# A change to a kernel

A Trainium2 kernel in Tile. Each change is traced through the code before it is run; then its result is given, and at the end why.

## The reference

~~~python
import numpy as np
def setup_inputs():
    B, N = 8, 2176
    return {
        "a": np.random.randn(B, N, N).astype(np.float32),
        "b": np.random.randn(B, N, N).astype(np.float32),
    }
def reference(a, b):
    prod = np.matmul(a, b)
    traces = np.diagonal(prod, axis1=1, axis2=2).sum(axis=-1)
    return traces.astype(np.float32)
import numpy as _np_drawn
_drawn = setup_inputs
def setup_inputs():
    _np_drawn.random.seed(228853995)
    return _drawn()
~~~

## The kernel

This version passes the check below.

~~~python
from contextlib import ExitStack
import concourse.bass as bass
import concourse.tile as tile
from concourse import mybir
from concourse._compat import with_exitstack
class Counted:
    def __init__(self, nc, name):
        self.sem, self.count = nc.alloc_semaphore(name), 0
    def by(self, ins, n=1):
        ins.then_inc(self.sem, n)
        self.count += n
        return self.count
@with_exitstack
def kernel_body(
    ctx: ExitStack,
    tc: tile.TileContext,
    a: bass.AP,
    b: bass.AP,
    out: bass.AP,
):
    nc = tc.nc
    P = 128
    BATCH, N, N2 = a.shape
    assert N == N2 and N % P == 0
    NT = N // P
    SIX, FIVE = 6, 5
    TWICE = 2 * SIX
    assert TWICE + FIVE == NT
    LAST = BATCH - 1
    UNEVEN, NARROW, COUNTS = 3, 736, (26, 98, 4)
    assert sum(COUNTS) == P and UNEVEN < LAST
    bf16 = mybir.dt.bfloat16
    f32 = mybir.dt.float32
    MUL, ADD = mybir.AluOpType.mult, mybir.AluOpType.add
    SLOTS = 3
    HALF = 8 * P
    const = ctx.enter_context(tc.tile_pool(name="const", bufs=1))
    big = ctx.enter_context(tc.tile_pool(name="big", bufs=1))
    psum = ctx.enter_context(tc.tile_pool(name="psum", bufs=1, space=bass.MemoryType.PSUM))
    at = big.tile([P, NT, N], bf16, tag="at")
    a_six = big.tile([P, TWICE, N], bf16, tag="a_six")
    b_six = big.tile([P, TWICE, N], bf16, tag="b_six")
    five = big.tile([P, FIVE, N], bf16, tag="five")
    identity32 = const.tile([P, P], f32, tag="identity32")
    identity16 = const.tile([P, P], bf16, tag="identity16")
    ones = const.tile([P, 1], f32, tag="ones")
    sums = const.tile([P, 2 * LAST], f32, tag="sums")
    late = const.tile([P, 8], f32, tag="late")
    diagonal = const.tile([P, P], bf16, tag="diagonal")
    result = const.tile([P, BATCH], f32, tag="result")
    slots = [psum.tile([P, 8, P], f32, tag=f"aT{k}", name=f"aT{k}") for k in range(SLOTS)]
    trace_ps = psum.tile([P, P], f32, tag="trace")
    total = psum.tile([1, 2 * LAST + 8], f32, tag="total")
    groups = [(0, SIX), (SIX * P, SIX), (TWICE * P, FIVE)]
    def tiles_of(rows, start, m):
        words = rows.bitcast(f32)
        dst = at[:, :, start:start + P * m].rearrange("q v (p r) -> q v p r", r=m)
        pairs, singles = [], []
        for first, bm in groups:
            v = first // P
            if bm % 2 == 0:
                for t in range(bm // 2):
                    pairs.append((v + 2 * t, first // 2 + t, bm // 2))
            else:
                singles += [(v + r, first + r, bm) for r in range(bm)]
        for v, c0, step in pairs:
            yield (
                [(f32, r, words[:, r, c0:c0 + step * (P - 1) + 1:step]) for r in range(m)],
                dst[:, v:v + 2, :, :],
                lambda ps: ps[:, 0:m, :].bitcast(bf16).rearrange("q r (p s) -> q s p r", s=2),
            )
        each = 16 // m
        for at0 in range(0, len(singles), each):
            some = singles[at0:at0 + each]
            yield (
                [
                    (bf16, n * m + r, rows[:, r, c0:c0 + step * (P - 1) + 1:step])
                    for n, (_, c0, step) in enumerate(some) for r in range(m)
                ],
                dst[:, some[0][0]:some[0][0] + len(some), :, :],
                lambda ps, k=len(some): ps.bitcast(bf16).rearrange("q a b -> q (a b)")[
                    :, 0:k * m * P
                ].rearrange("q (n r p) -> q n p r", r=m, p=P),
            )
    six_tiles = [
        t for g in range(2)
        for t in tiles_of(a_six[:, g * SIX:(g + 1) * SIX, :], g * SIX * P, SIX)
    ]
    five_tiles = list(tiles_of(five, TWICE * P, FIVE))
    tiles = five_tiles + six_tiles
    EACH, HEAD = len(tiles), len(five_tiles)
    SECOND = HEAD + len(six_tiles) // 2
    on_vector = [n for n in range(EACH) if n % 4 == 3]
    on_scalar = [n for n in range(EACH) if n % 4 != 3]
    def flat(t):
        return t.rearrange("p r k -> p (r k)")
    def six(src):
        return src[0:TWICE * P, :].rearrange("(g p r) k -> p g (r k)", g=2, r=SIX)
    def rows_of(src, start, m, r0, r1):
        return src[start:start + P * m, :].rearrange("(p r) k -> p (r k)", r=m)[:, r0 * N:r1 * N]
    by_twos = "p (g r) k -> p g (r k)"
    def last_b(v):
        if v < TWICE:
            return b_six[:, v, :]
        return five[:, v - TWICE, :]
    class Piece:
        def __init__(self, v0, v1, lo=0, hi=N, parts=((0, P),)):
            self.v0, self.v1, self.lo, self.hi, self.parts = v0, v1, lo, hi, parts
            t, base = (b_six, 0) if v0 < TWICE else (five, TWICE)
            start, m = next((s, m) for s, m in groups if s <= v0 * P < s + m * P)
            r0, r1 = v0 - start // P, v1 - start // P
            assert r1 <= m and (v1 - v0 == 1 or (lo, hi) == (0, N))
            self.dst = flat(t[:, v0 - base:v1 - base, :])[:, lo:hi + (v1 - v0 - 1) * N]
            src = b[LAST, start:start + P * m, :].rearrange("(p r) k -> p (r k)", r=m)
            self.src = src[:, r0 * N + lo:(r1 - 1) * N + hi]
    pieces = [
        Piece(0, 3), Piece(3, 6), Piece(6, 9), Piece(9, 12), Piece(12, 14),
        Piece(14, 15), Piece(15, 16),
        Piece(16, 17, 4 * P, N), Piece(16, 17, P, 4 * P), Piece(16, 17, 0, P),
    ]
    shares = [
        (0, N, 0), (0, N, 0), (0, N, 0), (0, N, 0), (0, 0, 6), (0, N, 0), (HALF, N, 2),
        (4 * P, 8 * P, 0), (0, 0, 0), (0, 0, 0),
    ]
    words, middle = flat(b_six[:, 0:2, :].bitcast(f32)), N // 2
    nc.scalar.dma_start(out=words, in_=rows_of(a[0], TWICE * P, FIVE, 0, 1))
    nc.scalar.copy(out=five[:, 0, :middle], in_=words[:, :middle])
    nc.vector.tensor_copy(out=five[:, 0, middle:], in_=words[:, middle:])
    with tc.tile_critical(no_gpsimd_drain=True) as section:
        def counted(name):
            return Counted(nc, name)
        d_a6, d_a5, d_b6, d_b5 = (counted(f"load_{x}") for x in ("a6", "a5", "b6", "b5"))
        d_half = [counted(f"half{g}") for g in range(2)]
        d_late = [counted(f"late{n}") for n in range(len(pieces))]
        zeros, ready = counted("zeros"), counted("ready")
        moved, made = nc.alloc_semaphore("moved"), nc.alloc_semaphore("made")
        free = [nc.alloc_semaphore(f"free{k}") for k in range(SLOTS)]
        scalar_done, vector_done = counted("scalar_done"), counted("vector_done")
        product, early, added = counted("product"), counted("early"), counted("added")
        parts, summed, resulted = counted("parts"), counted("summed"), counted("resulted")
        stored, idle = counted("stored"), nc.alloc_semaphore("idle")
        class Stay:
            def __init__(self, which):
                self.which, self.eng = which, nc.engines[which]
                self.regs = nc.alloc_registers(f"stay_{which.name}", engines=(which,))
                nc.regs_mov(self.regs, 0)
                self.head = f"stay_{which.name}_head"
                self.eng.br(self.head)
                nc.switch_bb(self.head)
            def mark(self):
                self.at = self.eng.mark_branch_hint_location()
            def end(self):
                after = f"stay_{self.which.name}_after"
                self.eng.br_lt(self.regs, 0, on_true=self.head, on_false=after).branch_hint(self.at)
                nc.switch_bb(after)
        gp = nc.gpsimd
        gp_stays = Stay(mybir.EngineType.Pool)
        gp_stays.mark()
        arrivals, b6_full = [], []
        def fetch(count, dst, src, opens=0):
            reached = count.by(gp.dma_start(out=dst, in_=src), 16)
            if opens:
                arrivals.append((count.sem, reached, opens))
        for n in range(BATCH):
            if n == 0:
                fetch(d_a5, flat(five[:, 1:FIVE, :]), rows_of(a[0], TWICE * P, FIVE, 1, FIVE), 1)
            else:
                gp.wait_ge(product.sem, 2 * n - 1)
                fetch(d_a5, flat(five), rows_of(a[n], TWICE * P, FIVE, 0, FIVE), 1)
                gp.wait_ge(made, EACH * n)
            if n < LAST:
                fetch(d_a6, a_six.rearrange(by_twos, g=2), six(a[n]), 2)
            else:
                for g in range(2):
                    fetch(
                        d_half[g], flat(a_six[:, g * SIX:(g + 1) * SIX, :]),
                        rows_of(a[n], g * SIX * P, SIX, 0, SIX), 1,
                    )
            if n == 0:
                tc.wait_critical_data_deps()
                gp.wait_ge(zeros.sem, 2)
                for t in (identity32, identity16):
                    ready.by(gp.affine_select(
                        out=t, in_=t, compare_op=mybir.AluOpType.not_equal, fill=1.0, base=0,
                        pattern=[[-1, P]], channel_multiplier=1,
                    ))
            if n < LAST:
                gp.wait_ge(made, EACH * n + HEAD)
                fetch(d_b5, flat(five), rows_of(b[n], TWICE * P, FIVE, 0, FIVE))
                if n:
                    gp.wait_ge(product.sem, 2 * n)
                dst, src = b_six.rearrange(by_twos, g=2), six(b[n])
                if n == UNEVEN:
                    cut, p0 = SIX * N - NARROW, 0
                    fetch(d_b6, dst[:, :, :cut], src[:, :, :cut])
                    for count in COUNTS:
                        p1 = p0 + count
                        fetch(d_b6, dst[p0:p1, :, cut:], src[p0:p1, :, cut:])
                        p0 = p1
                else:
                    fetch(d_b6, dst, src)
                b6_full.append(d_b6.count)
                continue
            gp.wait_ge(product.sem, 2 * n)
            for k, piece in enumerate(pieces):
                if piece.v0 == TWICE:
                    gp.wait_ge(made, EACH * n + HEAD)
                for p0, p1 in piece.parts:
                    fetch(d_late[k], piece.dst[p0:p1], piece.src[p0:p1])
        for _ in range(20):
            gp.sem_inc(idle)
        gp.drain()
        sp = nc.sync
        for sem, reached, opens in arrivals:
            sp.wait_ge(sem, reached)
            sp.sem_inc(moved, opens)
        pe = nc.tensor
        pe_stays = Stay(mybir.EngineType.PE)
        pe.wait_ge(ready.sem, 3)
        for k in range(SLOTS):
            pe.sem_inc(free[k])
        with pe.Fori(0, BATCH):
            for n, (moves, _, _) in enumerate(tiles):
                if n in (0, HEAD, SECOND):
                    pe.wait_ge(moved, 1).then_inc(moved, -1)
                ps = slots[n % SLOTS]
                pe.wait_ge(free[n % SLOTS], 1).then_inc(free[n % SLOTS], -1)
                for dtype, place, src in moves:
                    if dtype == f32:
                        last = pe.transpose(ps[:, place, :], src, identity32)
                    else:
                        ps16 = ps.bitcast(bf16).rearrange("q a b -> q (a b)")
                        last = pe.transpose(ps16[:, place * P:(place + 1) * P], src, identity16)
                last.then_inc(made, 1)
        pe_stays.mark()
        pe.wait_ge(product.sem, 2 * LAST)
        early.by(pe.matmul(total[:, 0:2 * LAST], ones, sums, start=True, stop=True))
        pe.wait_ge(scalar_done.sem, BATCH)
        pe.wait_ge(vector_done.sem, BATCH)
        work = []
        for k, (piece, (lo, hi, more)) in enumerate(zip(pieces, shares)):
            mine = []
            for v in range(piece.v0, piece.v1):
                row = last_b(v)
                for c in range(piece.lo, piece.hi, P):
                    if not lo <= c < hi:
                        mine.append((k, at[:, v, c:c + P], row[:, c:c + P]))
            work += mine
            if more:
                x = at[:, piece.v1 - 1, :]
                work += [(k, x[:, 0:P], x[:, 0:4 * P])] * more
        waited, real = -1, [w for w in work if w[2].shape[-1] == P]
        for w in work:
            k, x, y = w
            if k != waited:
                pe.wait_ge(d_late[k].sem, d_late[k].count)
                waited = k
            if y.shape[-1] == P:
                ins = pe.matmul(trace_ps, x, y, start=w is real[0], stop=w is real[-1])
            else:
                pe.matmul(slots[0][:, 0:4, :], x, y, start=True, stop=True)
        added.by(ins)
        act = nc.scalar
        act_stays = Stay(mybir.EngineType.Activation)
        act_stays.mark()
        for n in range(BATCH):
            for t in on_scalar:
                _, dst, view = tiles[t]
                if t == on_scalar[0] and n:
                    act.wait_ge(product.sem, 2 * n)
                act.wait_ge(made, EACH * n + t + 1)
                ins = act.copy(out=dst, in_=view(slots[t % SLOTS]))
                if t != on_scalar[-1]:
                    ins.then_inc(free[t % SLOTS], 1)
                else:
                    scalar_done.by(ins)
        dve = nc.vector
        dve_stays = Stay(mybir.EngineType.DVE)
        dve_stays.mark()
        ready.by(dve.memset(ones, 1.0))
        for t in (identity32, identity16):
            zeros.by(dve.memset(t, 0.0))
        def multiply_reduce(x, y, acc, out=None):
            return dve.tensor_tensor_reduce(
                out=x if out is None else out, in0=x, in1=y, scale=1.0, scalar=0.0,
                op0=MUL, op1=ADD, accum_out=acc,
            )
        for n in range(BATCH):
            for t in on_vector:
                _, dst, view = tiles[t]
                if t == on_vector[0] and n:
                    dve.wait_ge(product.sem, 2 * n)
                dve.wait_ge(made, EACH * n + t + 1)
                ins = dve.tensor_copy(out=dst, in_=view(slots[t % SLOTS]))
                if t != on_vector[-1]:
                    ins.then_inc(free[t % SLOTS], 1)
                else:
                    vector_done.by(ins)
            dve.wait_ge(vector_done.sem, n + 1).then_inc(free[on_vector[-1] % SLOTS], 1)
            dve.wait_ge(scalar_done.sem, n + 1).then_inc(free[on_scalar[-1] % SLOTS], 1)
            if n == LAST:
                continue
            for k, (load, full, t, v0) in enumerate((
                (d_b5, 16 * (n + 1), five, TWICE), (d_b6, b6_full[n], b_six, 0),
            )):
                dve.wait_ge(load.sem, full)
                product.by(multiply_reduce(
                    flat(at[:, v0:v0 + t.shape[1], :]), flat(t), sums[:, 2 * n + k:2 * n + k + 1],
                ))
        dve.wait_ge(early.sem, 1)
        dve.reduce_sum(
            out=result[:1, 0:LAST],
            in_=total[:, 0:2 * LAST].rearrange("o (b n) -> o b n", n=2),
            axis=mybir.AxisListType.X,
        )
        cols = 0
        for k, (piece, (lo, hi, _)) in enumerate(zip(pieces, shares)):
            if hi > lo:
                dve.wait_ge(d_late[k].sem, d_late[k].count)
                t, base = (b_six, 0) if piece.v0 < TWICE else (five, TWICE)
                if piece.v1 - piece.v0 > 1:
                    x = flat(at[:, piece.v0:piece.v1, :])
                    y = flat(t[:, piece.v0 - base:piece.v1 - base, :])
                else:
                    x, y = at[:, piece.v0, lo:hi], last_b(piece.v0)[:, lo:hi]
                parts.by(multiply_reduce(x, y, late[:, cols:cols + 1]))
                cols += 1
        dve.wait_ge(added.sem, 1)
        parts.by(multiply_reduce(identity32, trace_ps, late[:, cols:cols + 1], out=diagonal))
        cols += 1
        pe.wait_ge(parts.sem, cols)
        summed.by(pe.matmul(
            total[:, 2 * LAST:2 * LAST + cols], ones, late[:, :cols], start=True, stop=True,
        ))
        pe_stays.end()
        dve.wait_ge(summed.sem, 1)
        resulted.by(dve.reduce_sum(
            out=result[:1, LAST:], in_=total[:, 2 * LAST:2 * LAST + cols],
            axis=mybir.AxisListType.X,
        ))
        dve_stays.end()
        act.wait_ge(resulted.sem, 1)
        stored.by(act.dma_start(
            out=out.rearrange("(a b) -> a b", a=1), in_=result[:1, :],
        ), 16)
        act_stays.end()
        gp.wait_ge(resulted.sem, 1)
        gp_stays.end()
    landed = gp.to_reg(16)
    awaited = gp.wait_ge(stored.sem, landed).then_inc(stored.sem, 1)
    tc.add_manual_dep(
        awaited.ins, section.name,
        mybir.DependencyInfo(mybir.DependencyClass.NoSync, mybir.DependencyReason.DATA),
    )
_INS = ['a', 'b']
_OUTS = [((8,), 'float32')]
def kernel(**inputs):
    import numpy as _np
    import concourse.bacc as _bacc
    import concourse.tile as _tile
    from concourse import mybir as _mybir
    from concourse.bass_utils import run_bass_kernel_spmd as _run
    nc = _bacc.Bacc("TRN2", target_bir_lowering=False, num_devices=1)
    arrays, args = {}, []
    for name in _INS:
        a = _np.ascontiguousarray(inputs[name])
        if a.dtype.kind in "iu":
            a = a.astype(_np.int64)
        arrays[f"in_{name}_dram"] = a
        args.append(nc.dram_tensor(f"in_{name}_dram", a.shape, _mybir.dt.from_np(a.dtype), kind="ExternalInput").ap())
    for i, (shape, dtype) in enumerate(_OUTS):
        dt = _mybir.dt.from_np(_np.dtype(dtype))
        args.append(nc.dram_tensor(f"out_{i}_dram", shape, dt, kind="ExternalOutput").ap())
    with _tile.TileContext(nc) as tc:
        kernel_body(tc, *args)
    r = _run(nc, [arrays], core_ids=[0])
    got = tuple(r.results[0][f"out_{i}_dram"] for i in range(len(_OUTS)))
    return got[0]
~~~

## The check

Each version is built for the chip and then run in the instruction-level simulator with its race detector on. The run must end, and the outputs must be finite and agree with the reference within bounds. A version can fail by a data race, a semaphore race, a deadlock, NaN or inf, wrong values, a read of memory that it has not written, or a refusal by the build. The simulator fills memory that was never written with NaN and refuses most reads of bytes that still belong to an earlier tile. Tile gives a tile its slot at its first write; tiles of one tag take their slots in the order in which the code first writes them, while other ready work may be reordered; a deadlock over slots is found when the kernel is built.

## Change 1, to the kernel above

~~~diff
--- before.py
+++ after.py
@@ -27,7 +27,7 @@
     TWICE = 2 * SIX
     assert TWICE + FIVE == NT
     LAST = BATCH - 1
-    UNEVEN, NARROW, COUNTS = 3, 736, (26, 98, 4)
+    UNEVEN, NARROW, COUNTS = 3, 480, (20, 4, 104)
     assert sum(COUNTS) == P and UNEVEN < LAST
     bf16 = mybir.dt.bfloat16
     f32 = mybir.dt.float32
@@ -249,10 +249,14 @@
             if more:
                 x = at[:, piece.v1 - 1, :]
                 work += [(k, x[:, 0:P], x[:, 0:4 * P])] * more
+        LEAVE = 7
         waited, real = -1, [w for w in work if w[2].shape[-1] == P]
         for w in work:
             k, x, y = w
             if k != waited:
+                if k == LEAVE:
+                    pe.wait_ge(d_late[k].sem, 1)
+                    pe_stays.end()
                 pe.wait_ge(d_late[k].sem, d_late[k].count)
                 waited = k
             if y.shape[-1] == P:
@@ -332,7 +336,6 @@
         summed.by(pe.matmul(
             total[:, 2 * LAST:2 * LAST + cols], ones, late[:, :cols], start=True, stop=True,
         ))
-        pe_stays.end()
         dve.wait_ge(summed.sem, 1)
         resulted.by(dve.reduce_sum(
             out=result[:1, LAST:], in_=total[:, 2 * LAST:2 * LAST + cols],
~~~

### Trace

1. The diff, hunk by hunk.
- Hunk 1: `NARROW` 736 → 480, `COUNTS` (26, 98, 4) → (20, 4, 104). This touches the batch-3 loads into `b_six`, the semaphore `d_b6` and `b6_full[3]`.
- Hunk 2: `LEAVE = 7`. At the first `work` item of piece 7 it adds `pe.wait_ge(d_late[7].sem, 1)` and `pe_stays.end()`, ahead of the existing wait for `d_late[7].count`.
- Hunk 3: `pe_stays.end()` is removed from after the `summed` matmul. It carries a branch and a block switch, and no semaphore wait.

2. Hunk 1, shapes. 20 + 4 + 104 = 128, so the assert holds. `cut = 6*2176 - 480 = 12576`. The partition ranges 0:20, 20:24 and 24:128 cover columns 12576:13056 of both groups. Together with `dst[:, :, :cut]`, every byte of `b_six` is written once. The destination runs are 480 × 2 = 960 bytes. The DMAs cast fp32 to bf16 and are issued from `gp`, the engine that is allowed to cast.

3. Hunk 1, counts. Each `fetch` adds 16, and the number of DMAs is unchanged.
- `b6_full` = 16, 32, 48, then 48 + 4 × 16 = 112 for n = 3, then 128, 144, 160.
- Can `dve.wait_ge(load.sem, full)` at 112 pass early? The four DMAs of batch 3 share `d_b6`, but 112 is the full total with all four.
- Batch 4's `d_b6` fetch stands behind `gp.wait_ge(product.sem, 8)`. `product` reaches 8 only from the multiply that follows the 112 wait, so no foreign increment can fill the count.
- The Trainium skill, "DMA: Bandwidth & Descriptors", states that on the software path all 16 engines post their +1 whatever the shape. Partition counts of 20, 4 and 104 therefore still give 16 each.

4. Hunk 2, does `k == 7` occur in `work`? Piece 7 is `Piece(16, 17, 4*P, N)` with share (512, 1024, 0). `c` runs 512, 640, …, 2048. The values 512 to 896 go to DVE, and 1024 to 2048 (nine items) go to `mine`. So `LEAVE` fires exactly once, and `pe_stays.end()` is still called once.

5. The branch. `regs` is set to 0 by `regs_mov`, and `br_lt(self.regs, 0, ...)` tests 0 < 0. That is false, so PE falls to `stay_PE_after`. `self.at` was set by `pe_stays.mark()` right after the `Fori`, which is still before the new `end()`.

6. Emission order. `end()` calls `nc.switch_bb(after)`. Before the change the order was Pool head, PE head, Activation head, DVE head, PE after, DVE after, and so on. Now it is PE head, PE after, Activation head, DVE head. The PE instructions `pe.wait_ge(parts.sem, cols)` and the `summed` matmul are written while the DVE head is the current block, both before and after the change. PE reaches them in program order after `added.by(ins)`. The block handling of the builder is not printed, so no verdict rests on it.

7. The `trace_ps` group across the branch. `start` is on `real[0]` (piece 4, since shares 0 to 3 cover 0..N) and `stop` is on piece 9's item. The filler matmuls with `start=True` go to `slots[0]`, a different tile. A not-taken branch issues no matmul, so the written-bits of the `trace` bank stay set.

8. The new wait `pe.wait_ge(d_late[7].sem, 1)`. What increments that semaphore?
- `parts=((0, P),)` gives one `fetch`, so there is one DMA with `then_inc(sem, 16)` and `d_late[7].count` = 16.
- The same skill page states that the 16 arrive as separate +1 writes from engines that finish independently. Only the full count means the data has landed.
- The value 1 is therefore met by whichever of the sixteen engines posts first.
- Every other wait on a DMA semaphore here names a full total: `reached` in `arrivals`, `16*(n+1)` for `d_b5`, `b6_full[n]`, `d_late[k].count`, and `landed` = 16. This is the first wait on a fraction of one DMA's increment.

9. Does it expose data? Between the wait for 1 and the wait for 16 there is only the branch. `pe.wait_ge(d_late[k].sem, d_late[k].count)` still precedes the read of `five[:, 4, 1024:1152]`, so the matmul reads landed bytes and no data race follows.

10. Can it hang? Piece 7's fetch depends on `gp.wait_ge(product.sem, 14)` and `gp.wait_ge(made, EACH*7 + HEAD)`. Both are met before PE enters `work`, so the semaphore passes 1 on its way to 16.

11. Weighing. Hunk 1 closes on `b6_full[3]` = 112, and the data path closes on the wait for 16. What remains is step 8: on every schedule, a threshold of 1 lies inside one DMA's increment of 16, and different engine increments can meet it. Whether the detector counts a DMA's 16 as one event or as sixteen, the Trainium skill does not say. A pass, or a refusal over the moved block end, ranks lower. The forecast is a semaphore race on `late7` at `pe.wait_ge(d_late[k].sem, 1)`.

Verdict before the run: it fails with a semaphore race (chance of passing: 36 in 100).

### Result

The version failed with a semaphore race.

~~~text
SemaphoreRace: PE (I-511) waits for semaphore $113 late7 >= 1, which can be met part-way through Pool (I-166) (incremented it to 16): on hardware the wait may pass before all of it has landed.
~~~

## Trying a fix

Step 8 found this fault. The message's "late7 >= 1" is the added `pe.wait_ge(d_late[k].sem, 1)`, and its 16 is the increment of Pool (I-166), the one fetch of piece 7. The repair must name the full count there, which keeps the branch behind that piece.

~~~diff
--- before.py
+++ after.py
@@ -256,5 +256,5 @@
             if k != waited:
                 if k == LEAVE:
-                    pe.wait_ge(d_late[k].sem, 1)
+                    pe.wait_ge(d_late[k].sem, d_late[k].count)
                     pe_stays.end()
                 pe.wait_ge(d_late[k].sem, d_late[k].count)
~~~

With `d_late[7].count` = 16 the wait ends only when the whole DMA has landed, so no part of its increment can meet it. The second wait for 16 before the matmul stays true and consumes nothing. The fetch of piece 7 does not depend on PE work after this point, so no deadlock follows. What remains is the earlier place of `pe_stays.end()` and the new `COUNTS`, whose total of 112 was traced sound; both are small risks. Chance of passing: 91 in 100.

The patched version passed the check.

The run confirms that naming the full count removes the report, and that all three hunks pass together; hunk 1 was not tested alone, and nothing was run on a chip. The patch cures the partial wait. It gives up the branch's overlap with the landing of piece 7, and the next wait repeats it there. "must name the full count there" is too strong: deleting the line also removes the threshold. The code shows no other such wait.

## Why change 1 failed

The Trainium skill, "DMA: Bandwidth & Descriptors", states that each of the 16 engines posts its own +1 and that only the full 16 means all data has landed. The passing kernel waited on this semaphore only for `d_late[k].count`.

By the code, only the checker objects: nothing but the branch follows the partial wait, and the full wait still precedes PE's reads of piece 7 in `five` (not run on a chip).

The trace in hindsight. Step 8 decided it and holds; steps 9 and 10 rightly kept data and progress out of the fault. The recount of hunk 1 and of the nine PE items also holds.

The message settles the doubt of step 11: the detector does not treat a DMA's 16 as one indivisible event. Step 6 depended on block handling that is not printed and drew no verdict from it. The failing version built and the patched version keeps the moved `pe_stays.end()`, so that doubt is closed for the build and the simulator.

To carry over. When a change adds a wait on a semaphore that a DMA raises by 16, compare the threshold with the totals at which whole DMAs complete. Where the wait is not already ordered after that whole DMA, a value inside its increment can be met part-way, and the check can report a semaphore race even where a full wait follows before any read.
